# A change to a kernel

A Trainium2 kernel in raw Bass for eight cores. Each change is traced through the code before it is run; then its result is given, and at the end why.

## The inputs

From the reference program:

~~~python
D_MODEL = 1024
BATCH = 1
SEQ = 256
DEPTH = 1
MIX_WIDTH = D_MODEL
FOURIER_WIDTH = D_MODEL // 4
FOURIER_GROUPS = 4
FOURIER_GROUP_DIM = FOURIER_WIDTH // FOURIER_GROUPS
ATTN_WIDTH = MIX_WIDTH - FOURIER_WIDTH
HEAD_DIM = 64
ATTN_HEADS = ATTN_WIDTH // HEAD_DIM
IN_PROJ_WIDTH = FOURIER_WIDTH + 3 * ATTN_WIDTH
DILATED_BRANCHES = ((128, 1), (512, 4), (2048, 16))
Q_BLOCK = 128
ROPE_THETA = 10000.0
NEG_INF = -1e30
PEER_N_KEYS = 128
PEER_N_EXPERTS = PEER_N_KEYS * PEER_N_KEYS
PEER_HEADS = 8
PEER_KEY_DIM = 128
PEER_HALF = PEER_KEY_DIM // 2
PEER_TOPK = 16
TOKEN_CHUNK = 128
LN_EPS = 1e-5
DEEPNORM_ALPHA = (2.0 * DEPTH) ** 0.25
DEEPNORM_BETA = (8.0 * DEPTH) ** -0.25
kernel_name = "hymba_fnet_longnet_peer_encoder"
_drawn_inputs = setup_inputs
def setup_inputs(seed: int = 0) -> dict:
    key = jax.random.key(seed)
    ks = jax.random.split(key, 18)
    d = D_MODEL
    x = _normal(ks[0], (BATCH, SEQ, d), 1.0)
    c = _normal(ks[1], (BATCH, d), 1.0)
    positions = (jnp.arange(SEQ, dtype=jnp.int32)[None, :]
                 + jax.random.randint(ks[2], (BATCH, 1), 0, 1024, dtype=jnp.int32))
    w_ada = _normal(ks[3], (DEPTH, d, 6 * d), 0.2 * d ** -0.5)
    b_ada = _normal(ks[4], (DEPTH, 6 * d), 0.01)
    w_in = _normal(ks[5], (DEPTH, d, IN_PROJ_WIDTH), d ** -0.5)
    b_in = _normal(ks[6], (DEPTH, IN_PROJ_WIDTH), 0.01)
    w_fourier = _normal(ks[7], (DEPTH, FOURIER_GROUPS, FOURIER_GROUP_DIM, FOURIER_GROUP_DIM), FOURIER_GROUP_DIM ** -0.5)
    w_out = _normal(ks[8], (DEPTH, MIX_WIDTH, d), DEEPNORM_BETA * MIX_WIDTH ** -0.5)
    b_out = _normal(ks[9], (DEPTH, d), 0.01)
    ln1_gain = 1.0 + _normal(ks[10], (DEPTH, d), 0.02)
    ln1_bias = _normal(ks[11], (DEPTH, d), 0.02)
    w_peer_q = _normal(ks[12], (DEPTH, d, PEER_HEADS * PEER_KEY_DIM), d ** -0.5)
    peer_subkeys = _normal(ks[13], (DEPTH, PEER_HEADS, 2, PEER_N_KEYS, PEER_HALF), PEER_HALF ** -0.5)
    peer_u = _normal(ks[14], (DEPTH, PEER_N_EXPERTS, d), d ** -0.5)
    peer_v = _normal(ks[15], (DEPTH, PEER_N_EXPERTS, d), DEEPNORM_BETA)
    ln2_gain = 1.0 + _normal(ks[16], (DEPTH, d), 0.02)
    ln2_bias = _normal(ks[17], (DEPTH, d), 0.02)
    return {"x": x, "c": c, "positions": positions,
            "w_ada": w_ada, "b_ada": b_ada, "w_in": w_in, "b_in": b_in,
            "w_fourier": w_fourier, "w_out": w_out, "b_out": b_out,
            "ln1_gain": ln1_gain, "ln1_bias": ln1_bias,
            "w_peer_q": w_peer_q, "peer_subkeys": peer_subkeys,
            "peer_u": peer_u, "peer_v": peer_v,
            "ln2_gain": ln2_gain, "ln2_bias": ln2_bias}
def setup_inputs(seed=0):
    import zlib
    import numpy as np
    out = dict(_drawn_inputs(seed))
    spreads = {}
    factors = {'b_in': 3.024, 'ln2_gain': 2.86, 'ln2_bias': 2.874}
    for name, (base, spread) in spreads.items():
        noise = np.random.default_rng([zlib.crc32(name.encode()), seed]).standard_normal(out[name].shape)
        drawn = base * np.exp(spread * noise) if base else spread * noise
        out[name] = __import__('jax').numpy.asarray(drawn.astype(out[name].dtype))
    for name, factor in factors.items():
        out[name] = (out[name] * factor).astype(out[name].dtype)
    return out
~~~

## The kernel

This version passes the check below. Parts that the changes do not touch are left out, as marked.

~~~python
import math
import numpy as np
import concourse.bass as bass
from concourse import mybir
from contextlib import ExitStack
NCORES = 8
D, S = 1024, 256
KD = D // 128
OWN = S // NCORES
NJ = 128 // OWN
QC = D // NJ
FW, AW, NH, HD = 256, 768, 12, 64
NI = NH // NJ
NEXP, NK, PH, TOPK = 16384, 128, 8, 16
ALPHA = 2.0 ** 0.25
EPS = 1e-5
HEAD = [[2 * j, (8, 10, 9, 11)[j], 2 * j + 1] for j in range(NJ)]
WK, WV, WQ, WF, WEND = 0, AW, 2 * AW, 3 * AW, 3 * AW + FW
PITCH = 4096 + 256
WIN_PITCH, X_PITCH = 2 * WEND + 256, 2 * D + 256
T_MASK, T_SEQ, T_SUM, T_FREQ, T_IOTA, T_END = 0, 64, 192, 256, 288, 304
R_GAIN1, R_BIAS1, R_GAIN2, R_BIAS2, R_END = (n * QC for n in range(5))
R_GATE1, R_BOUT, R_GATE2, R_SPREAD = (n * QC for n in range(4))
R_OPEN_END = R_SPREAD + 128
M_C, M_SCALE1, M_SHIFT1, M_SCALE2, M_SHIFT2, M_VALUE, M_END = 0, 8, 16, 24, 32, 40, 46
K_TABLE, K_WF, K_CHAN, K_SMALL, K_POS, K_END = 0, 304, 432, 560, 608, 616
SLOTS = 9
GATHERS = 2 * TOPK
IDS_AT = (0, 1, 8, 16, 17, 24)
LATE = 2
SPLIT, HALF = 3, QC // 2
KEEP = {**{n: (512, 512) for n in range(GATHERS - 8, GATHERS - 3)}, GATHERS - 3: (512,)}
KEEP_LAST = 256
LOW_DVE = 512
def peer_encoder(nc, x, pack, rows, open_rows, in_bias, ada1, win, wmid, skt,
                 peer_uv, out):
    f32, f32r, i32, u32 = mybir.dt.float32, mybir.dt.float32r, mybir.dt.int32, mybir.dt.uint32
    ALU, ACT, AX = mybir.AluOpType, mybir.ActivationFunctionType, mybir.AxisListType
    with ExitStack() as ctx:
        base = (nc.sbuf_base + 63) // 64 * 64
        top = [0]
        def at(name, word, n, dt=f32):
            return nc.alloc_sbuf_tensor_at(name, [128, n], dt, offset=base + 4 * word)
        def new(name, n, dt=f32):
            top[0] += (n + 7) // 8 * 8
            return at(name, top[0] - (n + 7) // 8 * 8, n, dt)
        def sem(name):
            return ctx.enter_context(nc.semaphore(name))
        SLOT = [9216 * (n // 2) + 4096 * (n % 2) for n in range(8)]
        top[0] = 36864
        piece = [at(f"slot{n}", SLOT[n], 4096 + 1024 * (n % 2)) for n in range(8)]
        experts = at("experts", SLOT[4], SLOTS * 2 * D)
        STAGE = SLOT[7]
        rows4 = at("rows4", STAGE, R_END + NI * HD)
        bias_row = at("bias_row", STAGE + 1216, AW + FW)
        win_hi = [at(f"win_hi{q}", SLOT[2 * q], 2 * 2 * AW, f32r) for q in range(4)]
# ... lines 57 to 67 left out
        h2x = at("h2x", R3, KD * 128)
        prob, probT = new("prob", NI * S), new("probT", NI * S)
        wsel = at("wsel", top[0] - 2 * NI * S, GATHERS * OWN)
        mod2 = at("mod2", top[0] - 2 * NI * S, 2 * QC)
        acc, rope_w = at("acc", top[0] - 2 * NI * S, 512), at("rope_w", top[0] - 2 * NI * S + 512, 192)
        rowq, row_open = new("rowq", R_END), new("row_open", R_OPEN_END)
        xqs, x1, gate1, gate2, tq, hq = (new(n, QC) for n in ("xqs", "x1", "gate1", "gate2", "tq", "hq"))
        ht = at("ht", top[0] - 5 * QC, 2 * 2 * S)
        qr = at("qr", top[0] - 5 * QC, 2 * NI * HD)
        gtn, gt = new("gtn", KD * 64), new("gt", KD * 64)
        cands = at("cands", top[0] - 512, 512)
        mixT, h2T, qpT = new("mixT", KD * OWN), new("h2T", KD * OWN), new("qpT", 2 * 128)
        wcs_mask = new("wcs_mask", 512)
        wcs, mask = wcs_mask[:, 0:256], wcs_mask[:, 256:512]
        ident_t, same_t, group_t = new("ident", 128), new("same", 128), new("group", NJ)
        qz = new("qz", NH * OWN)
        packed = new("packed", K_END)
        const, smalls = packed[:, K_TABLE:K_TABLE + T_END], packed[:, K_SMALL:K_SMALL + M_END]
        wf, chans = packed[:, K_WF:K_WF + 128], packed[:, K_CHAN:K_CHAN + 128]
        poss = packed[:, K_POS:K_POS + 3].bitcast(i32)
        ones = new("ones", 128)
        csil, csilr = new("csil", 8), new("csilr", KD * OWN)
        modc, modc2 = new("modc", 16), new("modc2", 16)
        posf = new("posf", 3)
        rope_t = new("rope_t", 96)
        rope_cs = new("rope_cs", 192)
        stat, stat4 = new("stat", 16), new("stat4", 12 * NJ)
        eps = new("eps", 2)
        smax, ssum = new("smax", 6), new("ssum", 6)
        zt = new("zt", 128)
        subx = at("subx", R2, 512)
        candx = at("candx", R2 + 512, 256)
        onehot = at("onehot", R2 + 768, 256)
        cand8 = at("cand8", R2 + 1024, 64)
        sv, tv = new("sv", 64), new("tv", 32)
        si, tpos = new("si", 64, u32), new("tpos", 32, u32)
        sif, places = new("sif", 64), new("places", 16, u32)
        key_id, ids, lead = new("key_id", 16), new("ids", 32, i32), new("lead", 2)
        late_ids = new("late_ids", 3 * LATE, i32)
        gate, gsum, dots, act_w = new("gate", 32), new("gsum", 4), new("dots", 32), new("act_w", 32)
        assert base + 4 * top[0] <= 229376, top[0]
        PS = ctx.enter_context(nc.psum_tensor("PS", [128, 4096], f32))
        SCORE, PROBT = (7, 2, 5), (4, 1, 3)
        FLIP = (2, 5, 6, 7)
        SUB = ((0, 6), (1, 7))
        def bank(n, a=0, b=512):
            return PS[:, 512 * n + a:512 * n + b]
        group4 = group_t[:, :]
        stat_own, stat_quads = (a.rearrange("p (j b) -> p j b", j=NJ) for a in (stat4[:, 0:6 * NJ], bank(5, 0, 6 * NJ)))
        halves_own = stat4[:, :].rearrange("p (j b) -> p j b", j=NJ)
        halves_quads = bank(5, 0, 12 * NJ)
        ident = ident_t[:, :]
        maskT = const[:, T_MASK:T_MASK + 64].rearrange("p (t n) -> p t n", t=2)
        seq = const[:, T_SEQ:T_SEQ + 128].rearrange("p (t n) -> p t n", t=2)
        seq_sum = const[:, T_SUM:T_SUM + 64]
        same_token = same_t[:, :]
        sel4 = row_open[0:4, R_SPREAD:R_OPEN_END]
        own = same_t[:, 0:OWN]
        freq = const[:, T_FREQ:T_FREQ + 32]
        iota16 = const[:, T_IOTA:T_IOTA + 16]
        hn3 = hn[:, :].rearrange("p (t d) -> p t d", t=2)
        hnT3 = hnT[:, :].rearrange("p (k t) -> p k t", k=KD)
        ht4 = ht[:, :].rearrange("p (b k t) -> p b k t", b=2, k=2)
        hT_hi3 = hT_hi[:, :].rearrange("p (k t) -> p k t", k=KD)
        hT_lo3 = hT_lo[:, :].rearrange("p (k t) -> p k t", k=KD)
        hi3 = [w[:, :].rearrange("p (k n) -> p k n", k=2) for w in win_hi]
        lo3 = [w[:, :].rearrange("p (k n) -> p k n", k=2) for w in win_lo]
        gtn3 = gtn[:, :].rearrange("p (k n) -> p k n", k=KD)
        gt3 = gt[:, :].rearrange("p (k n) -> p k n", k=KD)
        csilr3 = csilr[:, :].rearrange("p (k t) -> p k t", k=KD)
        keys3 = keys[:, :].rearrange("p (t n) -> p t n", t=2)
        keyT3 = keyT[:, :].rearrange("p (n t) -> p n t", n=6)
        vals3 = vals[:, :].rearrange("p (t n) -> p t n", t=2)
        prob3 = prob[:, :].rearrange("p (i k) -> p i k", i=NI)
        probT4 = probT[:, :].rearrange("p (i k q) -> p i k q", i=NI, k=2)
# ... lines 143 to 148 left out
        rope_w4 = rope_w[:, :].rearrange("p (a t f) -> p a t f", a=2, t=3)
        wsel3 = wsel[:, :].rearrange("p (n t) -> p n t", n=GATHERS)
        def row(n):
            return rowq[:, n:n + QC]
        def expert(n):
            return experts[:, 2 * D * (n % SLOTS):2 * D * (n % SLOTS + 1)]
        def expert_u(n):
            return expert(n)[:, 0:D]
        def expert_v(n):
            return expert(n)[:, D:2 * D]
        def expert_in(eng, n):
            eng.wait_ge(in_expert[n % SLOTS], 16 * (n // SLOTS + 1))
        ADA, WIN = [0, 2, 4, 6], [1, 3, 5, 7]
# ... lines 162 to 164 left out
        def mid3(n):
            return piece[n % 8][:, 0:4096].rearrange("p (k n) -> p k n", k=4)
# ... lines 167 to 173 left out
        in_late_v = [[sem(f"in_late_v{n}_{h}") for n in range(LATE)] for h in range(2)]
        stored = sem("stored")
        ones_ok, qz_zero, csil_ok, csilr_ok = sem("ones_ok"), sem("qz_zero"), sem("csil_ok"), sem("csilr_ok")
        pe_rows, rows_ok, hn_ok, pe_hnT, hnT_ok = (
            sem("pe_rows"), sem("rows_ok"), sem("hn_ok"), sem("pe_hnT"), sem("hnT_ok"))
        pe_gt, gtn_ok, pe_wcs, wcs_ok = sem("pe_gt"), sem("gtn_ok"), sem("pe_wcs"), sem("wcs_ok")
        whi_ok, wlo_dve, wlo_pool, hth_ok, htl_ok = (
            sem("whi_ok"), sem("wlo_dve"), sem("wlo_pool"), sem("hth_ok"), sem("htl_ok"))
        var_ok, root_ok, ang_ok, sin_ok = sem("var_ok"), sem("root_ok"), sem("ang_ok"), sem("sin_ok")
        acc_ok, pe_mod, mod_ok, hT_dve, hT_act, gt_ok = (
            sem("acc_ok"), sem("pe_mod"), sem("mod_ok"), sem("hT_dve"), sem("hT_act"), sem("gt_ok"))
# ... lines 185 to 194 left out
        h2x_ok = sem("h2x_ok")
        ms_ok, pe_stats, hq_ok, pe_hqT, h2T_ok = (
            sem("ms_ok"), sem("pe_stats"), sem("hq_ok"), sem("pe_hqT"), sem("h2T_ok"))
        pe_q2, q2_ok, pe_qpT, qpT_ok, pe_sub, pe_hrep = (
            sem("pe_q2"), sem("q2_ok"), sem("pe_qpT"), sem("qpT_ok"), sem("pe_sub"), sem("pe_hrep"))
        ids_ok, late_ok, topv_ok, gexp_ok, dot_ok, gelu_ok, wsel_ok, pe_y = (
            sem("ids_ok"), sem("late_ok"), sem("topv_ok"), sem("gexp_ok"), sem("dot_ok"), sem("gelu_ok"), sem("wsel_ok"), sem("pe_y"))
        pe_late, final_ok = sem("pe_late"), sem("final_ok")
        dve_chain, topk_chain, pool_chain = sem("dve_chain"), sem("topk_chain"), sem("pool_chain")
        block = ctx.enter_context(nc.Block())
        @block.sync
        def _(sp):
            sp.dma_start(hn[0:32, :], x[0:32, 0:2 * D]).then_inc(in_x, 16)
            sp.dma_start(hn[32:128, :], x[32:128, 0:2 * D]).then_inc(in_x, 16)
            sp.dma_start(packed[:, :], pack).then_inc(in_pack, 16)
            for n in (*range(16), PEERQ, PEERQ + 1, GATE2, GATE2 + 1):
                slot = piece[n % 8]
                if n == 7:
                    sp.wait_ge(pe_wcs, 1)
                if n in (8, 10, 12, 14):
                    sp.wait_ge(pe_win, (n - 8) // 2 + 1)
                if n == PEERQ:
                    sp.wait_ge(pe_gate, 1)
                if n == GATE2:
                    sp.wait_ge(pe_z, 1)
                if n in ADA:
                    sp.dma_start(slot[:, :], ada1[n // 2, :, 0:4096]).then_inc(in_piece[n], 16)
                elif n in WIN:
                    sp.dma_start(slot[:, 0:WEND], win[n // 2, :, 0:WEND]).then_inc(in_half[n // 2], 16)
                    sp.dma_start(slot[:, WEND:], win[n // 2, :, WEND:2 * WEND]).then_inc(in_piece[n], 16)
                elif n == PEERQ + 1:
                    sp.dma_start(slot[:, 0:2048], wmid[n - 8, :, 0:2048]).then_inc(in_half[4], 16)
                    sp.dma_start(slot[:, 2048:4096], wmid[n - 8, :, 2048:4096]).then_inc(in_piece[n], 16)
                else:
                    sp.dma_start(slot[:, 0:4096], wmid[n - 8, :, 0:4096]).then_inc(in_piece[n], 16)
                if n == PEERQ + 1:
                    sp.wait_ge(pe_kT, 4)
                    sp.dma_start(skT[:, :], skt).then_inc(in_sk, 16)
            sp.wait_ge(final_ok, 1)
            sp.dma_start(out, hq[:, :]).then_inc(stored, 16)
            sp.wait_ge(stored, 16)
        @block.gpsimd
        def _(pool):
            pool.memset(ident_t[:, :], 1.0).then_inc(ones_pool, 1)
            pool.wait_ge(ones_pool, 1)
            pool.affine_select(ident_t[:, :], ident_t[:, :], [[-1, 128]], ALU.is_equal, 0.0, base=0,
                               channel_multiplier=1).then_inc(ident_ok, 1)
            pool.memset(qz[:, :], 0.0).then_inc(qz_zero, 1)
            count = [0]
            def link(ins):
                count[0] += 1
                ins.then_inc(pool_chain, 1)
                pool.wait_ge(pool_chain, count[0])
            pool.wait_ge(in_pack, 16)
            link(pool.tensor_copy(posf[:, :], poss[:, :]))
            for t in range(3):
                for a in range(2):
                    last = pool.tensor_scalar(rope_w4[:, a, t, :], freq, posf[:, t:t + 1], None, ALU.mult)
            link(last)
            TURN = 2.0 * math.pi
            C1 = 6.28125
            C2 = float(np.float32(np.round((TURN - C1) * 2 ** 21) / 2 ** 21))
            C3 = float(np.float32(TURN - C1 - C2))
            ROUND = 12582912.0
            for a, lead in ((0, 0.25), (1, 0.0)):
# ... lines 260 to 271 left out
            for q in range(4):
                for kk in range(2):
                    pool.wait_ge(whi_ok, 2 * q + kk + 1)
                    c = slice(LOW_DVE, 2 * AW)
                    pool.tensor_tensor(lo3[q][:, kk, c], win3[q][:, kk, c], hi3[q][:, kk, c].bitcast(f32),
                                       ALU.subtract).then_inc(wlo_pool, 1)
            for n in range(GATHERS - LATE):
                if n in IDS_AT:
                    pool.wait_ge(ids_ok, IDS_AT.index(n) + 1)
# ... lines 281 to 288 left out
            for i in range(LATE):
                n = GATHERS - LATE + i
                pool.wait_ge(pe_y, n - SLOTS + 1)
                pool.indirect_dma_start(expert_u(n), None, half_rows,
                                        bass.IndirectOffsetOnAxis(ap=late_ids[:, i:i + 1], axis=0))\
                    .then_inc(in_expert[n % SLOTS], 16)
            for h in range(2):
                for i in range(LATE):
                    c = (1 + h) * LATE + i
                    pool.indirect_dma_start(expert_v(GATHERS - LATE + i)[:, D // 2 * h:D // 2 * h + D // 2], None,
                                            quarter_rows,
                                            bass.IndirectOffsetOnAxis(ap=late_ids[:, c:c + 1], axis=0))\
                        .then_inc(in_late_v[h][i], 16)
        @block.scalar
        def _(act):
# ... lines 304 to 311 left out
            def root():
                roots[0] += 1
                act.wait_ge(var_ok, roots[0])
                act.activation(stat[:, 14:15], stat[:, 13:14], ACT.Sqrt, bias=eps[:, 0:1]).then_inc(root_ok, 1)
            root()
            root()
            act.wait_ge(pe_rows, 1)
            act.activation(rowq[:, :], PS[:, 3072:3072 + R_END], ACT.Copy).then_inc(rows_ok, 1)
            for b in range(4):
                act.wait_ge(pe_hnT, b + 1)
# ... lines 322 to 325 left out
            def upper_weights(q, kk):
                act.wait_ge(acc_ok, q + 1)
                act.wait_ge(*((in_half[q], 16) if kk == 0 else (in_piece[WIN[q]], 16)))
                act.activation(hi3[q][:, kk, :], win3[q][:, kk, 0:2 * AW], ACT.Copy).then_inc(whi_ok, 1)
# ... lines 330 to 356 left out
            for t in range(2):
                act.wait_ge(rope_k, t + 1)
                act.activation(vals3[:, t, :], PS[:, 1536 * t + AW:1536 * t + 2 * AW], ACT.Copy).then_inc(v_ok, 1)
            act.wait_ge(pe_win, 4)
            act.activation(zt[:, :], bank(6, 192, 320), ACT.Copy).then_inc(zt_ok, 1)
# ... lines 362 to 372 left out
                act.activation(probT4[:, i, :, :], bank(PROBT[i], 0, S).rearrange("p (k q) -> p k q", k=2), ACT.Copy)\
                    .then_inc(pT_ok, 1)
            act.activation(eps[:, 1:2], eps[:, 0:1], ACT.Sqrt)
            root()
            root()
            act.wait_ge(pe_mod2, 1)
            act.activation(mod2[:, :], bank(2), ACT.Copy).then_inc(mod2_ok, 1)
            act.wait_ge(h2T_ok, 1)
            act.activation(h2x[:, :].rearrange("p (n j t) -> p n j t", n=KD, j=NJ),
                           h2T[:, :].rearrange("p (n t) -> p n t", n=KD).unsqueeze(2)
                           .to_broadcast([128, KD, NJ, OWN]), ACT.Copy).then_inc(h2x_ok, 1)
            act.wait_ge(pe_q2, 1)
            act.activation(tq[:, :], bank(2, 0, QC), ACT.Copy).then_inc(q2_ok, 1)
            act.wait_ge(pe_qpT, 1)
            act.activation(qpT[:, :], bank(4, 0, 256), ACT.Copy).then_inc(qpT_ok, 1)
            for b in range(2):
                act.wait_ge(topv_ok, b + 1)
                act.activation(gate[:, 16 * b:16 * b + 16], gate[:, 16 * b:16 * b + 16], ACT.Exp,
                               accum_out=gsum[:, b:b + 1]).then_inc(gexp_ok, 1)
            for n in range(GATHERS):
                act.wait_ge(dot_ok, n + 1)
                act.activation(act_w[:, n:n + 1], dots[:, n:n + 1], ACT.Gelu).then_inc(gelu_ok, 1)
            act.activation(eps[:, 1:2], eps[:, 0:1], ACT.Sqrt)
            root()
        @block.vector
        def _(dve):
            count = {}
            def link(ins, signal=None):
                s = dve_chain if signal is None else signal
                count[id(s)] = count.get(id(s), 0) + 1
                ins.then_inc(s, 1)
                dve.wait_ge(s, count[id(s)])
            roots, means = [0], [0]
            def inverse_root():
                roots[0] += 1
                dve.wait_ge(root_ok, roots[0])
                link(dve.reciprocal(stat[:, 15:16], stat[:, 14:15]))
            def normalise_tile(t):
                for n in range(2):
                    link(dve.bn_stats(stat[:, 6 * n:6 * n + 6], hn3[:, t, 512 * n:512 * n + 512]))
                link(dve.bn_aggr(stat[:, 12:14], stat[:, 0:12].rearrange("p (a b) -> p a b", a=2)), var_ok)
                inverse_root()
                if t == 0:
                    dve.wait_ge(pe_xq, 1)
                link(dve.tensor_scalar(hn3[:, t, :], hn3[:, t, :], stat[:, 12:13], stat[:, 15:16],
                                       ALU.subtract, ALU.mult), hn_ok)
            def quad_statistics(src):
                link(dve.bn_stats(stat[:, 0:6], src))
                link(dve.tensor_tensor(stat_own, stat[:, 0:6].unsqueeze(1).to_broadcast([128, NJ, 6]),
                                       group4.unsqueeze(2).to_broadcast([128, NJ, 6]), ALU.mult), ms_ok)
                means[0] += 1
                dve.wait_ge(pe_stats, means[0])
                link(dve.bn_aggr(stat[:, 12:14], stat_quads), var_ok)
            def weigh(q):
                dve.wait_ge(in_piece[ADA[q]], 16)
                if q >= 1:
                    dve.wait_ge(pe_mod, q)
                w = ada3[q]
                link(dve.tensor_scalar(acc[:, :], w[:, 0, :], csil[:, 0:1], None, ALU.mult))
                for k in range(1, KD):
                    link(dve.scalar_tensor_tensor(acc[:, :], w[:, k, :], csil[:, k:k + 1], acc[:, :],
                                                  ALU.mult, ALU.add), acc_ok if k == KD - 1 else None)
            def lower_weights(q, kk):
                dve.wait_ge(whi_ok, 2 * q + kk + 1)
                c = slice(0, LOW_DVE)
                dve.tensor_tensor(lo3[q][:, kk, c], win3[q][:, kk, c], hi3[q][:, kk, c].bitcast(f32),
                                  ALU.subtract).then_inc(wlo_dve, 1)
            def rotate(src, dst, tmp, n, t):
                s3, d3 = (a.rearrange("p (n two f) -> p n two f", two=2, f=32) for a in (src, dst))
                t3 = tmp.rearrange("p (n two f) -> p n two f", two=2, f=32)
                cs, sn = (rope_cs4[:, a, t, :].unsqueeze(1).to_broadcast([128, n, 32]) for a in range(2))
                dve.tensor_tensor(t3[:, :, 0, :], s3[:, :, 1, :], sn, ALU.mult)
                dve.tensor_tensor(t3[:, :, 1, :], s3[:, :, 0, :], sn, ALU.mult)
                dve.tensor_tensor(d3[:, :, 0, :], s3[:, :, 0, :], cs, ALU.mult)
                link(dve.tensor_tensor(d3[:, :, 1, :], s3[:, :, 1, :], cs, ALU.mult))
                link(dve.tensor_tensor(d3[:, :, 0, :], d3[:, :, 0, :], t3[:, :, 0, :], ALU.subtract))
                return dve.tensor_tensor(d3[:, :, 1, :], d3[:, :, 1, :], t3[:, :, 1, :], ALU.add)
# ... lines 450 to 454 left out
            dve.wait_ge(csil_ok, 1)
            dve.tensor_copy(csilr3, csil[:, :].unsqueeze(2).to_broadcast([128, KD, OWN])).then_inc(csilr_ok, 1)
            dve.wait_ge(ident_ok, 1)
            dve.tensor_reduce(group_t[:, :], ident.rearrange("p (j t) -> p j t", j=NJ), AX.X, ALU.add)
            link(dve.tensor_reduce(own, ident.rearrange("p (j t) -> p t j", j=NJ), AX.X, ALU.add))
            link(dve.tensor_copy(same_t[:, OWN:].rearrange("p (j t) -> p j t", j=NJ - 1),
                                 own.unsqueeze(1).to_broadcast([128, NJ - 1, OWN])), same_ok)
            for q in range(4):
                weigh(q)
# ... lines 464 to 491 left out
            for t in range(2):
                link(rotate(PS[:, 1536 * t:1536 * t + AW], keys3[:, t, :], prob[:, :], NH, t), rope_k)
            for n, b, after in ((0, 0, 2), (4, 3, 4)):
                dve.wait_ge(pe_kT, after)
# ... lines 496 to 537 left out
            def signal(ins):
                done[0] += 1
                ins.then_inc(topk_chain, 1)
                return done[0]
            def each(op, lists, after):
                n = []
                for a, one in enumerate(lists):
                    if after:
                        dve.wait_ge(topk_chain, after[a])
                    n.append(signal(op(*one)))
                return n
            def first8(lists):
                n = each(lambda v, x, best, where: dve.max(best[:, 0:8], v), lists, None)
                n = each(lambda v, x, best, where: dve.max_index(where[:, 0:8], best[:, 0:8], v), lists, n)
                dve.wait_ge(topk_chain, n[-1])
            def next8(lists):
                n = each(lambda v, x, best, where: dve.match_replace(x, best[:, 0:8], v, -3.0e38), lists, None)
                n = each(lambda v, x, best, where: dve.max(best[:, 8:16], x), lists, n)
                n = each(lambda v, x, best, where: dve.max_index(where[:, 8:16], best[:, 8:16], x), lists, n)
                dve.wait_ge(topk_chain, n[-1])
            def sums(b, cand, width):
                n0 = 32 * b
                c3 = cand.rearrange("p (a b) -> p a b", a=width)
                link(dve.tensor_tensor(c3, sv[:, n0:n0 + width].unsqueeze(2).to_broadcast([128, width, width]),
                                       sv[:, n0 + 16:n0 + 16 + width].unsqueeze(1).to_broadcast([128, width, width]),
                                       ALU.add))
            def experts_of(b, r0, where, width):
# ... lines 565 to 570 left out
                o4 = onehot[:, 0:16 * width].rearrange("p (s n a) -> p s n a", s=2, a=width)
                link(dve.tensor_tensor(o3, places[:, :].unsqueeze(2).to_broadcast([128, 16, width]),
                                       iota16[:, 0:width].unsqueeze(1).to_broadcast([128, 16, width]), ALU.is_equal))
                link(dve.tensor_tensor(o4, o4, which.unsqueeze(2).to_broadcast([128, 2, 8, width]), ALU.mult))
                link(dve.tensor_reduce(key_id[:, :], o3, AX.X, ALU.add))
                link(dve.scalar_tensor_tensor(ids[:, 16 * b + r0 + skip:16 * b + r0 + 8], key_id[:, skip:8], float(NK),
                                              key_id[:, 8 + skip:16], ALU.mult, ALU.add), ids_ok)
            sub_x = subx[:, :].rearrange("p (n k) -> p n k", n=4)
            for b in range(2):
                n0, r = 32 * b, slice(16 * b, 16 * b + 16)
                dve.wait_ge(pe_sub, b + 1)
                halves = [(bank(SUB[b][s], 0, NK), sub_x[:, 2 * b + s, :], sv[:, n0 + 16 * s:n0 + 16 * s + 16],
# ... lines 583 to 594 left out
                experts_of(b, 8, tpos[:, 16 * b + 8:16 * b + 16], TOPK)
            last_ids = ids[:, GATHERS - LATE:GATHERS]
            dve.tensor_scalar(late_ids[:, 0:LATE], last_ids, 2.0, None, ALU.mult)
            dve.tensor_scalar(late_ids[:, LATE:2 * LATE], last_ids, 4.0, 2.0, ALU.mult, ALU.add)
            link(dve.tensor_scalar(late_ids[:, 2 * LATE:3 * LATE], last_ids, 4.0, 3.0, ALU.mult, ALU.add), late_ok)
            for b in range(2):
                r = slice(16 * b, 16 * b + 16)
                link(dve.tensor_scalar(gate[:, r], tv[:, r], tv[:, 16 * b:16 * b + 1], None, ALU.subtract), topv_ok)
            dve.wait_ge(gexp_ok, 2)
# ... lines 604 to 609 left out
            def dot(n):
                expert_in(dve, n)
                u = expert_u(n)
                dve.tensor_tensor_reduce(out=u, in0=u, in1=PS[:, 2048:3072], scale=1.0, scalar=0.0, op0=ALU.mult,
                                         op1=ALU.add, accum_out=dots[:, n:n + 1]).then_inc(dot_ok, 1)
            def select(n):
                dve.wait_ge(gelu_ok, n + 1)
                dve.tensor_scalar(wsel3[:, n, :], own, act_w[:, n:n + 1], gate[:, n:n + 1], ALU.mult, ALU.mult)\
                    .then_inc(wsel_ok, 1)
            for n in range(GATHERS - LATE):
                if n == 4:
                    dve.wait_ge(pe_gate, 2)
                    link(dve.tensor_scalar(gate2[:, :], bank(3, 0, QC), 1.0, None, ALU.add))
                    link(dve.tensor_scalar(x1[:, :], x1[:, :], ALPHA, None, ALU.mult))
                dot(n)
                select(n)
            dve.wait_ge(pe_y, GATHERS - SPLIT)
            link(dve.tensor_tensor(hq[:, :], bank(2, 0, QC), gate2[:, :], ALU.mult))
            link(dve.tensor_tensor(x1[:, :], x1[:, :], hq[:, :], ALU.add))
            for n in range(GATHERS - LATE, GATHERS):
                dot(n)
                if n > GATHERS - LATE:
                    select(n - 1)
            select(GATHERS - 1)
            for h in range(2):
                c = slice(HALF * h, HALF * h + HALF)
                dve.wait_ge(pe_late, h + 1)
                link(dve.tensor_tensor(hq[:, c], bank(h, 0, HALF), gate2[:, c], ALU.mult))
                link(dve.tensor_tensor(x1[:, c], x1[:, c], hq[:, c], ALU.add))
                link(dve.bn_stats(stat[:, 6 * h:6 * h + 6], x1[:, c]))
            link(dve.tensor_tensor(halves_own, stat[:, 0:12].unsqueeze(1).to_broadcast([128, NJ, 12]),
                                   group4.unsqueeze(2).to_broadcast([128, NJ, 12]), ALU.mult), ms_ok)
            dve.wait_ge(pe_stats, 3)
            link(dve.bn_aggr(stat[:, 12:14], halves_quads.rearrange("p (a b) -> p a b", b=6)), var_ok)
            link(dve.scalar_tensor_tensor(x1[:, :], x1[:, :], stat[:, 12:13], row(R_GAIN2), ALU.subtract, ALU.mult))
            inverse_root()
            dve.scalar_tensor_tensor(hq[:, :], x1[:, :], stat[:, 15:16], row(R_BIAS2), ALU.mult, ALU.add)\
                .then_inc(final_ok, 1)
        @block.tensor
        def _(pe):
            mm = pe.matmul
            def flip(dst, src):
                return pe.transpose(dst, src, ident)
            def quad(n, a=0, j=0):
                return PS[32 * j:32 * j + 32, 512 * n + a:512 * n + a + QC]
            pe.wait_ge(ones_ok, 1)
            pe.wait_ge(in_bias_row, 16)
            for t in range(2):
                for n in range(0, AW, 512):
                    e = min(n + 512, AW)
                    mm(PS[:, 1536 * t + n:1536 * t + e], ones[0:1, :], bias_row[0:1, n:e], start=True, stop=False,
                       skip_group_check=True)
            pe.wait_ge(in_pack, 16)
            pe.wait_ge(ident_ok, 1)
            pe.wait_ge(in_rows, 16)
            pe.wait_ge(in_open, 16)
            for n in range(0, R_END, 512):
                last = mm(PS[:, 3072 + n:3072 + n + 512], sel4, rows4[0:4, n:n + 512], start=True, stop=True)
            last.then_inc(pe_rows, 1)
            pe.wait_ge(ident_ok, 1)
            pe.wait_ge(in_x, 32)
            for j in range(NJ):
                last = mm(PS[32 * j:32 * j + 32, 2560:2560 + QC], ident[0:32, 0:32], hn3[0:32, 0, QC * j:QC * j + QC],
                          start=True, stop=True)
            last.then_inc(pe_xq, 1)
            for t in range(2):
# ... lines 676 to 685 left out
            pe.wait_ge(hnT_ok, 4)
            mm(bank(6, 0, NI * HD), sel4, rows4[0:4, R_END:R_END + NI * HD], start=True, stop=False,
               skip_group_check=True)
            for n in range(2):
                mm(bank(6, 192 + 64 * n, 256 + 64 * n), bias_row[0:1, AW + 128 * n:AW + 128 * n + 128],
                   const[0:1, T_SUM:T_SUM + 64], start=False, stop=False, skip_group_check=True)
            for h0 in (0, 64):
                for n in range(2):
                    for c in range(2):
                        mm(PS[h0:h0 + 64, 2560 + 128 * n + 64 * c:2624 + 128 * n + 64 * c],
                           chans[h0:h0 + 64, 64 * c:64 * c + 64], wf[h0:h0 + 64, 64 * n:64 * n + 64],
                           start=True, stop=True)
            for j in range(NJ):
                for t in range(2):
                    last = mm(PS[32 * j:32 * j + 32, 2816 + 128 * t:2944 + 128 * t], maskT[:, t, :], ident,
                              start=True, stop=True)
            last.then_inc(pe_wcs, 1)
            def mod_columns(q):
                pe.wait_ge(acc_ok, q + 1)
                for a in range(4):
                    last = mm(bank(7, 4 * q + a, 4 * q + a + 1), acc[:, 128 * a:128 * a + 128], ones[:, 0:1],
                              start=True, stop=True)
                last.then_inc(pe_mod, 1)
            mod_columns(0)
            for k in range(KD):
                for t in range(2):
                    last = mm(bank(2, 64 * k, 64 * k + 64), hn3[:, t, 128 * k:128 * k + 128], seq[:, t, :],
                              start=t == 0, stop=t == 1)
            last.then_inc(pe_gt, 1)
            for q in range(4):
                w, end = win3[q], q == 3
                def tokens(kk, ns):
                    for t in range(2):
                        for n in ns:
                            tok, c = slice(128 * t, 128 * t + 128), slice(512 * n, 512 * n + 512)
                            k = 2 * q + kk
                            products = ((hT_hi3, hi3[q]), (hT_hi3, lo3[q]), (hT_lo3, hi3[q]))
                            for i, (h, weights) in enumerate(products):
                                last = mm(bank(3 * t + n), h[:, k, tok], weights[:, kk, c],
                                          start=n == 2 and k == 0 and i == 0, stop=k == KD - 1 and i == 2,
                                          skip_group_check=True)
                    return last
                for kk in range(2):
# ... lines 729 to 731 left out
                    for j in range(NJ):
                        c0 = WQ + NI * HD * j
                        last = mm(PS[32 * j:32 * j + 32, 3072:3072 + NI * HD], ht4[:, q % 2, kk, 0:OWN],
                                  w[:, kk, c0:c0 + NI * HD], start=False, stop=end and kk == 1,
                                  skip_group_check=True)
                    if end and kk == 1:
                        last.then_inc(pe_q, 1)
# ... lines 739 to 778 left out
            def by_cond(k):
                return csilr3[:, k, :]
            def key_pairs(pairs, b, tiles):
                for n in pairs:
                    for t in tiles:
                        last = flip(bank(b, (n % 2) * S + 128 * t, (n % 2) * S + 128 * t + 128),
                                    keys3[:, t, 128 * n:128 * n + 128])
                last.then_inc(pe_kT, 1)
# ... lines 787 to 814 left out
            for i in range(NI):
# ... lines 816 to 818 left out
                last.then_inc(pe_pT, 1)
            mm(bank(5, QC, 2 * QC), sel4, row_open[0:4, R_BOUT:R_BOUT + QC], start=True, stop=False,
               skip_group_check=True)
            for i in range(NI):
                pe.wait_ge(pT_ok, i + 1)
                for j in range(NJ):
                    h = HEAD[j][i]
                    p0, c0 = 64 * (h % 2), 32 * (h // 2)
                    for k in range(2):
                        last = mm(PS[p0:p0 + 64, c0:c0 + 32], vals3[:, k, HD * h:HD * h + HD],
                                  probT4[:, i, k, 32 * j:32 * j + 32], start=k == 0, stop=k == 1)
            last.then_inc(pe_av, 1)
            pe.wait_ge(mixa_ok, 1)
            pe.wait_ge(mix_ok, 1)
            quad_product(OUT, lambda k: mixT3[:, k, :], 5, QC, pe_z, opened=True)
            def stats_of_quads(n):
                pe.wait_ge(ms_ok, n)
                pe.wait_ge(same_ok, 1)
                mm(stat_quads, same_token, stat_own, start=True, stop=True).then_inc(pe_stats, 1)
            quad_product(SCALE2, by_cond, 2, 0, chunks=range(3))
            stats_of_quads(1)
# ... lines 840 to 847 left out
            for b in range(2):
                last = flip(bank(1, 256 + 128 * b, 384 + 128 * b), hq[:, 128 * b:128 * b + 128])
            last.then_inc(pe_hqT, 1)
            pe.wait_ge(h2T_ok, 1)
            for k in range(KD):
# ... lines 853 to 856 left out
                for j in range(NJ):
                    last = mm(quad(2, 0, j), h2T4[:, k % 2, k // 2, :],
                              mid3(PEERQ + k // 4)[:, k % 4, QC * j:QC * j + QC], start=k == 0, stop=k == KD - 1)
            last.then_inc(pe_q2, 1)
# ... lines 861 to 866 left out
            for b in range(2):
                for s in range(2):
                    for j in range(NJ):
                        c0 = 512 * SUB[b][s]
                        last = mm(PS[32 * j:32 * j + 32, c0:c0 + NK],
                                  qpT[64 * s:64 * s + 64, 128 * b + 32 * j:128 * b + 32 * j + 32],
                                  skT3[64 * s:64 * s + 64, 2 * j + b, :], start=True, stop=True)
                last.then_inc(pe_sub, 1)
            pe.wait_ge(h2x_ok, 1)
            for k in range(KD):
                n = 4 * (k % 2) + k // 2
                last = flip(PS[:, 2048 + 128 * k:2048 + 128 * k + 128], h2x[:, 128 * n:128 * n + 128])
            last.then_inc(pe_hrep, 1)
            quad_product(GATE2, by_cond, 3, 0, pe_gate, R_GATE2)
            def keep_at_work(widths):
                for width in widths:
                    mm(bank(7, 0, width), ident, packed[:, 0:width], start=True, stop=True)
            for n in range(GATHERS - SPLIT):
                pe.wait_ge(wsel_ok, n + 1)
                expert_in(pe, n)
                v = expert_v(n).rearrange("p (h j c) -> p h j c", h=2, j=NJ)
                for j in range(NJ):
                    last = mm(quad(2, 0, j).rearrange("p (h c) -> p h c", h=2), wsel3[:, n, :], v[:, :, j, :],
                              start=n == 0, stop=n == GATHERS - SPLIT - 1)
                last.then_inc(pe_y, 1)
                keep_at_work(KEEP.get(n, ()))
            def half_product(n, h):
                for j in range(NJ):
                    c0 = D // 2 * h + HALF * j
                    last = mm(PS[32 * j:32 * j + 32, 512 * h:512 * h + HALF], wsel3[:, n, :], expert_v(n)[:, c0:c0 + HALF],
                              start=n == GATHERS - SPLIT, stop=n == GATHERS - 1)
                return last
            n = GATHERS - SPLIT
            pe.wait_ge(wsel_ok, n + 1)
            expert_in(pe, n)
            half_product(n, 0)
            half_product(n, 1).then_inc(pe_y, 1)
            keep_at_work(KEEP[n])
            for h in range(2):
                for i in range(LATE):
                    n = GATHERS - LATE + i
                    pe.wait_ge(wsel_ok, n + 1)
                    pe.wait_ge(in_late_v[h][i], 16)
                    last = half_product(n, h)
                last.then_inc(pe_late, 1)
            keep_at_work((KEEP_LAST,))
            pe.wait_ge(ms_ok, 3)
            mm(halves_quads, same_token, stat4[:, :], start=True, stop=True).then_inc(pe_stats, 1)
def constant_table(core):
    tab = np.zeros((128, T_END), np.float64)
    token = (OWN * core + np.arange(S)) % S
    own = OWN * core + np.arange(OWN)
    off = token[None, :] - own[:, None]
    n = np.zeros(off.shape)
    for window, dil in ((128, 1), (512, 4), (2048, 16)):
        n += (off % dil == 0) & (np.abs(off) <= window // 2)
    mask = np.where(n > 0, np.log(np.maximum(n, 1)), -1e30) * HD ** 0.5
    tab[:, T_MASK:T_MASK + 64] = mask.reshape(OWN, 2, 128).transpose(2, 1, 0).reshape(128, 64)
    ang = 2 * np.pi * ((token[:, None] * (OWN * core + np.arange(OWN))[None, :]) % S) / S
    both = np.concatenate([np.cos(ang), -np.sin(ang)], 1) / math.sqrt(S * HD)
    tab[:, T_SEQ:T_SEQ + 128] = both.reshape(2, 128, 64).transpose(1, 0, 2).reshape(128, 128)
    tab[:, T_SUM:T_SUM + 64] = both.sum(0)[None, :]
    tab[:, T_FREQ:T_FREQ + 32] = (np.float32(10000.0) ** (-np.arange(32, dtype=np.float32) / np.float32(32)))
    tab[:, T_IOTA:T_IOTA + 16] = np.arange(16)
    return tab.astype(np.float32)
def channel_table():
    c = np.arange(64)
    ang = 2 * np.pi * (np.outer(c, c) % 64) / 64
    return np.tile(np.concatenate([np.cos(ang), np.sin(ang)], 1), (2, 1)).astype(np.float32)
def kernel(x, c, positions, w_ada, b_ada, w_in, b_in, w_fourier, w_out, b_out, ln1_gain, ln1_bias, w_peer_q,
           peer_subkeys, peer_u, peer_v, ln2_gain, ln2_bias):
    import concourse.bacc as bacc
# ... lines 939 to 944 left out
    def columns(v):
        return v.reshape(KD, 128).T
    def pairs(v):
        return v.reshape(NJ, 2, 128).transpose(2, 1, 0).reshape(128, KD)
# ... lines 949 to 970 left out
    shared = {"rows": rows, "open_rows": open_rows, "in_bias": in_bias,
              "ada1": ada1, "win": win, "wmid": wmid, "skt": skt,
              "peer_uv": np.ascontiguousarray(np.concatenate(
                  [peer_u[0], peer_v[0].reshape(NEXP, NJ, 2, HALF).transpose(0, 2, 1, 3).reshape(NEXP, D)], 1))}
    in_maps = []
    for core in range(NCORES):
        token = (OWN * core + np.arange(S)) % S
        own = slice(OWN * core, OWN * core + OWN)
        xr = np.ascontiguousarray(x[0][token].reshape(2, 128, D).transpose(1, 0, 2)).reshape(128, 2 * D)
        xr = np.concatenate([xr, np.zeros((128, X_PITCH - 2 * D), np.float32)], 1)
        pos = np.ascontiguousarray(np.concatenate(
            [positions[0][token].reshape(2, 128).T, np.tile(positions[0, own], NJ)[:, None]], 1))
# ... lines 983 to 991 left out
    args = [nc.dram_tensor(n, in_maps[0][n].shape, mybir.dt.from_np(in_maps[0][n].dtype), kind="ExternalInput").ap()
            for n in names]
    out = nc.dram_tensor("out", (128, QC), mybir.dt.float32, kind="ExternalOutput").ap()
# ... lines 995 to 999 left out
~~~

## The check

Each version is built for the chip and then run in the instruction-level simulator with its race detector on. The run must end, and the outputs must be finite and agree with the reference within bounds. A version can fail by a data race, a semaphore race, a deadlock, NaN or inf, wrong values, a read of memory that it has not written, or a refusal by the build. The simulator fills memory that was never written with NaN and refuses most reads of bytes that still belong to an earlier tile.

## Change 1, to the kernel above

~~~diff
--- before.py
+++ after.py
@@ -29,7 +29,7 @@
 IDS_AT = (0, 1, 8, 16, 17, 24)
 LATE = 2
 SPLIT, HALF = 3, QC // 2
-KEEP = {**{n: (512, 512) for n in range(GATHERS - 8, GATHERS - 3)}, GATHERS - 3: (512,)}
+KEEP = {**{n: (512, 512) for n in range(GATHERS - 8, GATHERS - 3)}, GATHERS - 3: (512, 512, 512)}
 KEEP_LAST = 256
 LOW_DVE = 512
 def peer_encoder(nc, x, pack, rows, open_rows, in_bias, ada1, win, wmid, skt,
@@ -91,7 +91,7 @@
         posf = new("posf", 3)
         rope_t = new("rope_t", 96)
         rope_cs = new("rope_cs", 192)
-        stat, stat4 = new("stat", 16), new("stat4", 12 * NJ)
+        stat, stat4 = new("stat", 16), new("stat4", 6 * NJ)
         eps = new("eps", 2)
         smax, ssum = new("smax", 6), new("ssum", 6)
         zt = new("zt", 128)
@@ -114,7 +114,6 @@
             return PS[:, 512 * n + a:512 * n + b]
         group4 = group_t[:, :]
         stat_own, stat_quads = (a.rearrange("p (j b) -> p j b", j=NJ) for a in (stat4[:, 0:6 * NJ], bank(5, 0, 6 * NJ)))
-        halves_own = stat4[:, :].rearrange("p (j b) -> p j b", j=NJ)
         halves_quads = bank(5, 0, 12 * NJ)
         ident = ident_t[:, :]
         maskT = const[:, T_MASK:T_MASK + 64].rearrange("p (t n) -> p t n", t=2)
@@ -231,8 +230,8 @@
                     sp.wait_ge(pe_kT, 4)
                     sp.dma_start(skT[:, :], skt).then_inc(in_sk, 16)
             sp.wait_ge(final_ok, 1)
-            sp.dma_start(out, hq[:, :]).then_inc(stored, 16)
-            sp.wait_ge(stored, 16)
+            sp.dma_start(out[:, 0:HALF], hq[:, 0:HALF]).then_inc(stored, 16)
+            sp.wait_ge(stored, 32)
         @block.gpsimd
         def _(pool):
             pool.memset(ident_t[:, :], 1.0).then_inc(ones_pool, 1)
@@ -394,6 +393,8 @@
                 act.activation(act_w[:, n:n + 1], dots[:, n:n + 1], ACT.Gelu).then_inc(gelu_ok, 1)
             act.activation(eps[:, 1:2], eps[:, 0:1], ACT.Sqrt)
             root()
+            act.wait_ge(final_ok, 2)
+            act.dma_start(out[:, HALF:QC], hq[:, HALF:QC]).then_inc(stored, 16)
         @block.vector
         def _(dve):
             count = {}
@@ -636,15 +637,15 @@
                 dve.wait_ge(pe_late, h + 1)
                 link(dve.tensor_tensor(hq[:, c], bank(h, 0, HALF), gate2[:, c], ALU.mult))
                 link(dve.tensor_tensor(x1[:, c], x1[:, c], hq[:, c], ALU.add))
-                link(dve.bn_stats(stat[:, 6 * h:6 * h + 6], x1[:, c]))
-            link(dve.tensor_tensor(halves_own, stat[:, 0:12].unsqueeze(1).to_broadcast([128, NJ, 12]),
-                                   group4.unsqueeze(2).to_broadcast([128, NJ, 12]), ALU.mult), ms_ok)
+                link(dve.bn_stats(stat[:, 6 * h:6 * h + 6], x1[:, c]), ms_ok)
             dve.wait_ge(pe_stats, 3)
             link(dve.bn_aggr(stat[:, 12:14], halves_quads.rearrange("p (a b) -> p a b", b=6)), var_ok)
             link(dve.scalar_tensor_tensor(x1[:, :], x1[:, :], stat[:, 12:13], row(R_GAIN2), ALU.subtract, ALU.mult))
             inverse_root()
-            dve.scalar_tensor_tensor(hq[:, :], x1[:, :], stat[:, 15:16], row(R_BIAS2), ALU.mult, ALU.add)\
-                .then_inc(final_ok, 1)
+            for h in range(2):
+                c = slice(HALF * h, HALF * h + HALF)
+                dve.scalar_tensor_tensor(hq[:, c], x1[:, c], stat[:, 15:16], row(R_BIAS2)[:, c], ALU.mult, ALU.add)\
+                    .then_inc(final_ok, 1)
         @block.tensor
         def _(pe):
             mm = pe.matmul
@@ -910,8 +911,11 @@
                     last = half_product(n, h)
                 last.then_inc(pe_late, 1)
             keep_at_work((KEEP_LAST,))
-            pe.wait_ge(ms_ok, 3)
-            mm(halves_quads, same_token, stat4[:, :], start=True, stop=True).then_inc(pe_stats, 1)
+            pe.wait_ge(ms_ok, 4)
+            for j in range(NJ):
+                last = mm(halves_quads[:, 12 * j:12 * j + 12], same_t[32 * j:32 * j + 32, :],
+                          stat[32 * j:32 * j + 32, 0:12], start=True, stop=True)
+            last.then_inc(pe_stats, 1)
 def constant_table(core):
     tab = np.zeros((128, T_END), np.float64)
     token = (OWN * core + np.arange(S)) % S
~~~

### Trace

1. The hunks, in order.
 - `KEEP[29]` grows to three widths of 512. It touches bank 7, `ident` and `packed`.
 - `stat4` shrinks from 48 to 24 words, and later SBUF addresses move down.
 - The name `halves_own` goes; `halves_quads`, 48 columns of bank 5, stays.
 - SP stores `hq[:, 0:HALF]` only and waits `stored` at 32.
 - ACT waits `final_ok` at 2 and stores `hq[:, HALF:QC]`.
 - DVE drops the masked product; each half's `bn_stats` now signals `ms_ok`.
 - The final `hq` write is split in two, each adding 1 to `final_ok`.
 - PE waits `ms_ok` at 4 and issues four matmuls with 32 contraction rows into bank 5, in place of one with 128.

2. `KEEP`. Does a wider keep-alive read past a buffer or collide? `packed` has `K_END` = 616 words and the reads are `packed[:, 0:512]`. The output `bank(7, 0, 512)` is exactly one bank. Entries 24 to 28 already write the same 512 columns with the same operands. The printed DVE and ACT lines in this phase read banks 0, 1, 2, 3, 4 and 5, not 7. The score reads of bank 7 precede `ids_ok`, and so the gathers that `expert_in` waits for. This only adds PE time.

3. `stat4`. Is any use wider than 24 words left? `NJ` = 4, so `stat_own` is `stat4[:, 0:24]`, an exact fit. The two 48-word users were `halves_own` and `stat4[:, :]` in the last matmul, and the diff removes both. `new` rounds 24 to 24, so `eps` and what follows move down by 24 words, still in 8-word steps. The aliases anchored on `top[0]` are all created before `stat4`. This closes, with less space used.

4. `ms_ok` counts. Does any wait become wrong? `quad_statistics` gives one increment per call; PE's printed call is `stats_of_quads(1)` and the last statistics wait was 3, so two calls came before. Half 0's `bn_stats` makes it 3 and half 1's makes it 4. `link` keeps its count per semaphore, so DVE itself waits for 3 and then 4. PE's `pe.wait_ge(ms_ok, 4)` therefore needs both halves, `stat[:, 0:6]` and `stat[:, 6:12]`. Every increment comes from DVE, each after a completed wait. `pe_stats` still gets one increment, its third, from the last of the four matmuls. The Trainium skill's TensorE page states that matmuls complete in program order, so that increment covers all four.

5. The arithmetic. Does the new product give the old layout? `same_t[p, m]` is 1 where p and m agree modulo 32, and `group4[p, j]` selects quadrant j. The old output was column 12j+b of row m = `stat[32j + m % 32, b]`. The new matmul j contracts `same_t[32j:32j+32, :]` ([32,128]) with `stat[32j:32j+32, 0:12]` ([32,12]). For j = 0 it fills columns 0 to 11 from rows 0 to 31; for j = 2, columns 24 to 35 from rows 64 to 95; for j = 3, columns 36 to 47 from rows 96 to 127. The values agree. `halves_quads.rearrange("p (a b) -> p a b", b=6)` still sees eight groups.

6. Accumulation bits. Does the second `start=True` spoil the first result? Each start clears the bits of bank 5, not the data. Every group is a single matmul on its own 12 columns, so nothing later accumulates. Columns 0 to 11 keep their sums on that account.

7. Array tiles. Operands at partitions 0, 32, 64 and 96 with 32 rows place the four matmuls on four different row tiles. The output `halves_quads[:, 12*j:12*j+12]` starts at partition 0 and spans all 128 partitions each time, always in bank 5. Are these writes ordered? No wait stands between them; only queue order does. The Trainium skill's TensorE page says that matmuls on distinct row groups run concurrently, starting about 4 ns apart. Its PSUM page says that different row tiles cannot access one PSUM bank at the same time, that software must order them, and that such writes to one bank and quadrant raise a collision at four or more fp32 columns. Here there are 12 columns and all four quadrants are shared. Disjoint columns do not help, because the rule is by bank and quadrant.

8. Does the surrounding code ever rely on such a pair? The subkey products use `qpT[64 * s:64 * s + 64, ...]`, two row tiles, with `c0 = 512 * SUB[b][s]`. `SUB` sends s = 0 to banks 0 and 1 and s = 1 to banks 6 and 7. The `chans[h0:h0 + 64, ...]` products write `PS[h0:h0 + 64, ...]`, so different quadrants. The `sel4` and `bias_row` products all start at row 0. In these places row tiles are kept apart by bank or quadrant; the new loop keeps neither. The suspicion stands.

9. Legality of the new operands. Row starts 0, 32, 64 and 96 are those the TensorE material allows. Both operands are fp32 in SBUF and share start partitions. The output is fp32 within one bank. No refusal follows from this.

10. The final halves. Does SP store before its bytes exist? `stat[:, 15:16]` is linked in `inverse_root`, and `x1` by the link before it. Half 0 writes `hq[:, 0:128]` and raises `final_ok` to 1; half 1 writes `hq[:, 128:256]` and raises it to 2. DVE runs in strict FIFO order, so 1 means half 0 and 2 means both. `row(R_BIAS2)[:, c]` slices a 256-word row at 0:128 and 128:256. Earlier readers of `hq` are DVE instructions, each linked, or transposes signalled before `h2T`.

11. The stores. Can 32 be met early? Two DMAs add 16 each, so 32 needs every increment of both and no partial mix satisfies it. Their destinations `out[:, 0:128]` and `out[:, 128:256]` are disjoint. ACT issues after its last `root()`, which does not depend on SP, so no cycle forms. ACT is a hardware DMA issuer, and these are plain copies.

12. Weighing. Everything but step 7 closes. The four statistics matmuls are overlapping writers of bank 5 from different row tiles, back to back with no wait, on every schedule. If the checker takes queue order on the PE as sufficient, the numbers are correct and the version would run through; that is the remaining doubt. The forecast is a PSUM bank conflict reported at the closing statistics product, before the output store.

Verdict before the run: it fails with a data race (chance of passing: 36 in 100).

### Result

The version failed with a data race.

~~~text
PsumBankConflict: PSUM bank conflict (core 0): PE WRITE(PS) and the earlier PE WRITE(PS) both use PSUM bank 5, partitions 0-31, and nothing orders them: the earlier instruction is PE instruction #717 and engine PE is only synchronized with PE instructions through #715. PSUM collision: two Tensor Engine matmuls from different row tiles (stationary operands at SBUF partitions 0 and 32, tiling mode 32x128) write the same PSUM bank quadrant (partitions 0-127 and 0-127) without ordering. The PE array runs different row tiles of one tiling mode concurrently; on trn2 this is NRT error 1004 (PSUM_COLLISION) at 4 or more fp32 columns per matmul and silently wrong sums at 1-2 columns.
Prior Instruction I-2100 :  PE Matmult wait:S[ms_ok]>=4 out=[dt.float32@PS_set+2560:[[4096, 128], [1, 12]]] in=[dt.float32@stat_113_set:[[16, 32], [1, 12]], dt.float32@same_101_set:[[128, 32], [1, 128]]] start_tensor_calc=True stop_tensor_calc=True tile_size=(32, 128) tile_position=(0, 0) 
Current Instruction I-2101 :  PE Matmult out=[dt.float32@PS_set+2572:[[4096, 128], [1, 12]]] in=[dt.float32@stat_113_set+512:[[16, 32], [1, 12]], dt.float32@same_101_set+4096:[[128, 32], [1, 128]]] start_tensor_calc=True stop_tensor_calc=True tile_size=(32, 128) tile_position=(32, 0) 
~~~

## Trying a fix

Step 7 found it: the `stat` rows at partitions 0 and 32 put I-2100 and I-2101 on tiles (0, 0) and (32, 0), both in bank 5. A repair must make each product wait for the previous one's completion; `pe_stats` can carry that chain without masks or new storage.

~~~diff
--- before.py
+++ after.py
@@ -639,5 +639,5 @@
                 link(dve.tensor_tensor(x1[:, c], x1[:, c], hq[:, c], ALU.add))
                 link(dve.bn_stats(stat[:, 6 * h:6 * h + 6], x1[:, c]), ms_ok)
-            dve.wait_ge(pe_stats, 3)
+            dve.wait_ge(pe_stats, 2 + NJ)
             link(dve.bn_aggr(stat[:, 12:14], halves_quads.rearrange("p (a b) -> p a b", b=6)), var_ok)
             link(dve.scalar_tensor_tensor(x1[:, :], x1[:, :], stat[:, 12:13], row(R_GAIN2), ALU.subtract, ALU.mult))
@@ -914,7 +914,7 @@
             pe.wait_ge(ms_ok, 4)
             for j in range(NJ):
-                last = mm(halves_quads[:, 12 * j:12 * j + 12], same_t[32 * j:32 * j + 32, :],
-                          stat[32 * j:32 * j + 32, 0:12], start=True, stop=True)
-            last.then_inc(pe_stats, 1)
+                pe.wait_ge(pe_stats, 2 + j)
+                mm(halves_quads[:, 12 * j:12 * j + 12], same_t[32 * j:32 * j + 32, :],
+                   stat[32 * j:32 * j + 32, 0:12], start=True, stop=True).then_inc(pe_stats, 1)
 def constant_table(core):
     tab = np.zeros((128, T_END), np.float64)
~~~

The two earlier statistics products leave `pe_stats` at 2. The four products then wait for 2, 3, 4 and 5 and raise it to 6, which `bn_aggr` awaits, so no two row tiles overlap in bank 5. Every wait is met by an earlier product, so no cycle forms. The remaining risks are a left-out use of `pe_stats` and a fault in the split stores that the stop hid; both look small. Chance of passing: 90 in 100.

The patched version passed the check.

The run confirms that chaining the four products through `pe_stats` satisfies the check, and that the split stores and the wait at `2 + NJ` hold with it; the patched version was not run on a chip. The patch cures the fault. It gives up the overlap of the four row tiles, and its first wait, for 2, adds no order. A repair did not have to make each product wait for the previous one: giving each row tile its own output bank was another way. The starting count of 2 rests partly on left-out lines.

## Why change 1 failed

The rule is in the message and on the Trainium skill's PSUM page: different row tiles of one tiling mode may not write one bank and quadrant unordered, and disjoint columns do not help.

The hazard is real on a chip: each matmul has 12 fp32 columns, and the PSUM page reports error 1004 for such writes at four or more. This kernel on a chip: not run.

The old product was one 128-row matmul, so no second row tile existed.

The trace in hindsight. The forecast before the first run was right, and by the real cause. Step 7 decided it, and step 8 supported it with `SUB`, which parts the two row tiles by bank.

Recounted: 12·4 = 48 columns; `ms_ok` 2 + 2 = 4; `stored` 16 + 16 = 32; 6·4 = 24 words; in the patched version, `pe_stats` 2 + 4 = 6.

The result settles the doubt in step 12: queue order on PE does not satisfy the checker across these row tiles. Step 4's prior count of two rests partly on left-out lines; the patched version keeps the `ms_ok` wait at 4 and runs. Its single increment of `pe_stats` is now four. The accesses of steps 2, 3, 10 and 11 stand unchanged in the patched version.

To carry over. When matmuls of one tiling mode run from different row tiles, as when one matmul is split along its contraction rows into pieces at partitions 0, 32, 64 and 96, check that those of different row tiles write different PSUM banks or quadrants, or are ordered by a wait or an explicit drain; disjoint columns of one bank are not enough.
